# A change to a kernel

A Trainium2 kernel in raw Bass. Each change is traced through the code before it is run; then its result is given, and at the end why.

## The inputs

From the reference program:

~~~python
D_MODEL = 1024
BATCH = 1
SEQ = 256
DEPTH = 2
DEC_BATCH = 8
DEC_SEQ = 1
PAST_LEN = 2048
PAGE_SIZE = 128
N_MIXERS = 2
N_RET_LAYERS = (DEPTH + 1) // 2
N_GLA_LAYERS = DEPTH // 2
RET_HEADS = 4
RET_DK = D_MODEL // RET_HEADS
RET_DV = 2 * RET_DK
RET_CHUNK = 64
ROPE_BASE = 10000.0
GLA_HEADS = 4
GLA_DK = D_MODEL // (2 * GLA_HEADS)
GLA_DV = D_MODEL // GLA_HEADS
GLA_RANK = 16
GLA_TAU = 16.0
GLA_CHUNK = 16
N_EXPERTS = 64
TOP_K = 8
N_GROUPS = 8
TOPK_GROUPS = 4
D_EXPERT = D_MODEL // 4
D_SHARED = D_EXPERT
ROUTED_SCALE = 2.5
MOE_BLOCK = 128
EPS = 1e-6
kernel_name = "hybrid_retnet_gla_moe_adaln_step"
_drawn_inputs = setup_inputs
def setup_inputs(seed: int = 0) -> dict:
    key = jax.random.key(seed)
    ks = iter(jax.random.split(key, 40))
    def nrm(shape, scale):
        return jax.random.normal(next(ks), shape, jnp.float32) * scale
    def gain(shape):
        return 1.0 + nrm(shape, 0.02)
    D = D_MODEL
    ret_w = 2 * RET_HEADS * RET_DK + 2 * RET_HEADS * RET_DV
    gla_w = 2 * GLA_HEADS * GLA_DK + 2 * GLA_HEADS * GLA_DV
    return {
        "x_prompt": nrm((BATCH, SEQ, D), 1.0),
        "x_sample": nrm((DEC_BATCH, DEC_SEQ, D), 1.0),
        "state_ret": nrm((N_RET_LAYERS, DEC_BATCH, RET_HEADS, RET_DK, RET_DV), 0.1),
        "state_gla": nrm((N_GLA_LAYERS, DEC_BATCH, GLA_HEADS, GLA_DK, GLA_DV), 0.1),
        "c_prompt": nrm((BATCH, D), 1.0),
        "c_sample": nrm((DEC_BATCH, D), 1.0),
        "ret_w_in": nrm((N_RET_LAYERS, D, ret_w), D ** -0.5),
        "ret_norm_g": gain((N_RET_LAYERS, RET_HEADS * RET_DV)),
        "ret_w_out": nrm((N_RET_LAYERS, RET_HEADS * RET_DV, D), (RET_HEADS * RET_DV) ** -0.5),
        "gla_w_in": nrm((N_GLA_LAYERS, D, gla_w), D ** -0.5),
        "gla_w_a1": nrm((N_GLA_LAYERS, D, GLA_RANK), D ** -0.5),
        "gla_w_a2": nrm((N_GLA_LAYERS, GLA_RANK, GLA_HEADS * GLA_DK), GLA_RANK ** -0.5),
        "gla_b_a": nrm((N_GLA_LAYERS, GLA_HEADS * GLA_DK), 0.1),
        "gla_norm_g": gain((N_GLA_LAYERS, GLA_HEADS * GLA_DV)),
        "gla_w_out": nrm((N_GLA_LAYERS, GLA_HEADS * GLA_DV, D), (GLA_HEADS * GLA_DV) ** -0.5),
        "ada_w": nrm((DEPTH, D, 6 * D), 0.5 * D ** -0.5),
        "ada_b": nrm((DEPTH, 6 * D), 0.02),
        "norm_mix_g": gain((DEPTH, D)),
        "norm_ffn_g": gain((DEPTH, D)),
        "moe_w_router": nrm((DEPTH, D, N_EXPERTS), D ** -0.5),
        "moe_router_bias": nrm((DEPTH, N_EXPERTS), 0.01),
        "moe_w_gate": nrm((DEPTH, N_EXPERTS, D, D_EXPERT), D ** -0.5),
        "moe_w_up": nrm((DEPTH, N_EXPERTS, D, D_EXPERT), D ** -0.5),
        "moe_w_down": nrm((DEPTH, N_EXPERTS, D_EXPERT, D), D_EXPERT ** -0.5),
        "sh_w_gate": nrm((DEPTH, D, D_SHARED), D ** -0.5),
        "sh_w_up": nrm((DEPTH, D, D_SHARED), D ** -0.5),
        "sh_w_down": nrm((DEPTH, D_SHARED, D), D_SHARED ** -0.5),
        "final_norm_g": gain((D,)),
    }
def setup_inputs(seed=0):
    import zlib
    import numpy as np
    out = dict(_drawn_inputs(seed))
    spreads = {}
    factors = {'ret_norm_g': 2.702, 'gla_norm_g': 5.946, 'final_norm_g': 3.088}
    for name, (base, spread) in spreads.items():
        noise = np.random.default_rng([zlib.crc32(name.encode()), seed]).standard_normal(out[name].shape)
        drawn = base * np.exp(spread * noise) if base else spread * noise
        out[name] = __import__('jax').numpy.asarray(drawn.astype(out[name].dtype))
    for name, factor in factors.items():
        out[name] = (out[name] * factor).astype(out[name].dtype)
    return out
~~~

## The kernel

This version passes the check below. Parts that the changes do not touch are left out, as marked.

~~~python
import concourse.bass as bass
import numpy as np
from concourse import mybir
from contextlib import ExitStack
F32 = mybir.dt.float32
BF16 = mybir.dt.bfloat16
I32 = mybir.dt.int32
ALU = mybir.AluOpType
ACT = mybir.ActivationFunctionType
AX = mybir.AxisListType
P = 128
D = 1024
DC = D // P
TP = 256
NS = 8
T = TP + NS
# ... lines 17 to 20 left out
RH, RDK, RDV = 4, 256, 512
# ... lines 22 to 24 left out
NE, TOPK, NG, TOPG = 64, 8, 8, 4
DE = D // 4
# ... lines 27 to 32 left out
TT = 3
# ... lines 34 to 44 left out
HEAVY = 7
HEAVY_TILE = [(0, 0, 64), (1, 64, 32), (2, 96, 32)]
HEAVY_BLOCKS = [(0, 0), (0, 32), (1, 64), (2, 96)]
# ... lines 48 to 59 stand in the diff
        a0, a1 = TAB[name]
        t[:, a0:a1] = np.asarray(a, np.float32).reshape(P, a1 - a0)
    half = RDK // 2
# ... lines 63 to 65 left out
    put("cos", np.cos(ang.astype(np.float64)))
    put("sin", np.sin(ang.astype(np.float64)))
    lg = np.log1p(-np.power(2.0, -5.0 - np.arange(RH)))
    i, j = np.arange(TP)[None, :], np.arange(P)[:, None]
    put("decay", np.stack([np.where(i >= j, np.exp(lg[h] * (i - j)), 0.0) for h in range(RH)], 1))
    jj = np.arange(TP).reshape(2, P).T
    put("kdec", np.stack([np.exp(lg[h] * (TP - 1 - jj)) for h in range(RH)], 2))
    q, r = np.arange(P)[:, None], np.arange(P)[None, :]
    put("causal", q <= r)
    put("ident", q == r)
    put("before", q < r)
    put("ones", np.ones((P, P)))
    put("pick", np.arange(P)[:, None] % COPY == np.arange(NS)[None, :])
    put("own", np.arange(6)[None, :] // 3 == np.arange(P)[:, None] // CAP)
    put("own4", np.arange(12)[None, :] // 3 == np.arange(P)[:, None] // 32)
    g = np.arange(NG)
    put("gtri", np.tile((g[None, :] < g[:, None]).reshape(1, -1), (P, 1)))
    put("iota", np.tile(np.arange(NE + 1)[None], (P, 1)))
    put("valid", np.stack([np.arange(P) < n for _, n in TOKENS], 1))
    put("row", np.stack([TP - np.arange(P), P - np.arange(P), np.maximum(ABSENT - 2 * np.arange(P), 0)], 1))
    return t
GAMMA = [float(1.0 - 2.0 ** (-5.0 - h)) for h in range(RH)]
class Chain:
    def __init__(self, sem):
        self.sem, self.n = sem, 0
    def link(self, eng, ins):
        self.n += 1
        ins.then_inc(self.sem, 1)
        eng.wait_ge(self.sem, self.n)
class Core:
    pass
def build(nc, inp, out):
    ctx = ExitStack()
    with ctx:
        k = Core()
        k.nc, k.inp, k.out = nc, inp, out
# ... lines 102 to 114 left out
        k.sem = lambda name: k.mine.append(nc.alloc_semaphore(name=name)) or k.mine[-1]
        k.ring = sb("ring", RING * SLOT)
        k.tab = sb("tab", TABW)
# ... lines 118 to 122 left out
        k.rstd = sb("rstd", RH * T)
# ... lines 124 to 130 left out
        k.h_rows = [nc.dram_tensor(f"h_rows{layer}", (ABSENT, D), F32, kind="Internal").ap() for layer in range(DEPTH)]
        k.condT = sb("condT", DC * 32)[:, :].rearrange("p (c s) -> p c s", c=DC)
        k.ps = ctx.enter_context(nc.psum_tensor("ps", [P, 8, 512], F32))
        k.const = lambda name: k.tab[:, TAB[name][0]:TAB[name][1]]
        k.ident = k.const("ident")
        k.ones = k.const("ones")
# ... lines 137 to 163 left out
def plan_loads(inp):
    plan = []
    def moe(layer):
        what = f"shared{layer}"
        for name in ("sh_w_gate", "sh_w_up", "sh_w_down"):
            w = inp[name][layer]
            plan.append((what, w.rearrange("(k p) n -> p k n", p=P)))
        for r in range(ROUNDS):
            for name, e in ROUND:
                plan.append((f"moe{layer}", inp[name][layer][r * EPI + e].rearrange(ROWS.format("p"), p=P)))
    def condition(g):
        w = inp["ada_w"][g // 6][:, g % 6 * D:(g % 6 + 1) * D].rearrange("(p k) n -> p k n", k=DC)
# ... lines 176 to 179 left out
    for t in range(24):
        col = IN_ORDER[t] if t < 16 else t
        plan.append(("ret_in", inp["ret_w_in"][0][:, col * 256:(col + 1) * 256].rearrange("(k p) n -> p k n", k=DC)))
        if t in CONDITION_AFTER:
            condition(CONDITION_AFTER[t])
        for i in STATES_AT.get(t, []):
            b, pair = divmod(i, 2)
            plan.append(("ret_state", inp["state_ret"][0, b, 2 * pair:2 * pair + 2]
                         .rearrange("h (c p) n -> p (h c) n", p=P)))
    for half in range(2):
        for h in range(RH):
            plan.append(("ret_out", inp["ret_w_out"][0][h * RDV:(h + 1) * RDV, half * 512:(half + 1) * 512]
# ... lines 192 to 196 left out
    for t, col in enumerate(GLA_ORDER):
        plan.append(("gla_in", inp["gla_w_in"][0][:, col * 256:(col + 1) * 256].rearrange("(k p) n -> p k n", k=DC)))
        if t in GLA_STATES_AT:
            i = GLA_STATES_AT[t]
            plan.append(("gla_state", inp["state_gla"][0, 2 * i:2 * i + 2].rearrange("b h p n -> p (b h) n")))
    condition(GLA_MID)
    for half in range(2):
        for j in range(2):
            plan.append(("gla_out", inp["gla_w_out"][0][j * 512:(j + 1) * 512, half * 512:(half + 1) * 512]
# ... lines 206 to 209 left out
    plan.append(("final_gain", inp["final_norm_g"].rearrange("(p k n) -> p k n", p=1, k=1).to_broadcast([P, 2, D])))
# ... lines 211 to 222 left out
def load_until(k, sp, last):
    while k.issued < min(last, len(k.plan)):
        n = k.issued
        src = k.plan[n][1]
        if n >= RING:
            sp.wait_ge(k.ring_free[n % RING], n // RING)
        sp.dma_start(slot(k, n, src.shape[2]), src).then_inc(k.ring_full[n % RING], 16)
        k.issued += 1
def load_router(k, sp, layer):
    wr, bias = router_weights(k)
    sp.dma_start(wr, k.inp["moe_w_router"][layer].rearrange("(c p) e -> p c e", p=P)).then_inc(k.router[layer], 16)
    sp.dma_start(bias, k.inp["moe_router_bias"][layer:layer + 1, :].to_broadcast([P, NE]))\
# ... lines 235 to 242 left out
class Setup:
    def __init__(self, k, sq, tmp, root):
        self.k, self.sq, self.tmp, self.root = k, sq, tmp, root
        (self.s_tab, self.s_x, self.s_vec, self.s_cond, self.s_silu, self.s_ct, self.s_vt, self.s_xt, self.s_cc,
         self.s_vc, self.s_xc) = (k.sem(f"setup_{n}") for n in (
             "tables_loaded", "x_loaded", "vectors_loaded", "cond_loaded", "cond_silu", "cond_transposed",
             "vectors_transposed", "x_transposed", "cond_out", "vectors_out", "x_out"))
        self.s_sq, self.s_sum, self.s_ms, self.s_rt, self.s_gain, self.s_h, self.s_samples = (
            k.sem(f"norm00_{n}") for n in ("squared", "summed", "meansq", "root", "gains", "chunk", "samples"))
        sc = k.scratch
        self.xn = sc[:, 0:TT * D].rearrange("p (t d) -> p t d", t=TT)
        self.vn = sc[:, 3072:3072 + 2 * P].rearrange("p (t d) -> p t d", t=2)
        self.cn = sc[0:NCOND, 3400:3400 + D]
    def sync(self, sp):
# ... lines 257 to 263 stand in the diff
        at = 0
        for name, rows in (("ada_b", 96), ("norm_mix_g", 16), ("norm_ffn_g", 16), ("ret_norm_g", 16),
                           ("gla_norm_g", 8), ("final_norm_g", 8), ("gla_b_a", 4)):
            src = inp[name]
# ... lines 268 to 271 left out
    def scalar(self, act):
# ... lines 273 to 275 left out
        for c in range(DC):
            act.wait_ge(self.s_xc, c + 1)
            nc.scalar.activation(self.sq[:, c, :], k.x[:, c, :], ACT.Square).then_inc(self.s_sq, 1)
# ... lines 279 to 286 left out
    def tensor(self, pe):
        k, nc = self.k, self.k.nc
        cn_c = self.cn.rearrange("s (q c) -> s q c", c=DC)
        pe.wait_ge(self.s_tab, 16)
        pe.wait_ge(self.s_silu, 1)
        for c in range(DC):
            mm = nc.tensor.transpose(k.ps[:, 6, c * NCOND:(c + 1) * NCOND], cn_c[:, :, c], k.ident[0:NCOND, 0:NCOND])
        mm.then_inc(self.s_ct, 1)
        pe.wait_ge(self.s_x, 16 * TT)
        for c in range(DC):
            if c >= 4:
                pe.wait_ge(self.s_xc, c - 3)
            for t, (t0, n) in enumerate(TOKENS):
                mm = nc.tensor.transpose(k.ps[:, c % 4, t0:t0 + n], self.xn[0:n, t, c * P:(c + 1) * P],
                                         k.ident[0:n, 0:n])
            mm.then_inc(self.s_xt, 1)
        pe.wait_ge(self.s_vec, 16 * 7)
        for t, rows in ((0, 128), (1, 36)):
            mm = nc.tensor.transpose(k.ps[:, 7, t * P:t * P + rows], self.vn[0:rows, t, :], k.ident[0:rows, 0:rows])
        mm.then_inc(self.s_vt, 1)
        for c in range(DC):
            pe.wait_ge(self.s_sq, c + 1)
            mm = nc.tensor.matmul(k.ps[:, 5, 0:T], k.ones, self.sq[:, c, :], start=(c == 0), stop=(c == DC - 1))
        mm.then_inc(self.s_sum, 1)
    def vector(self, v):
        k, nc = self.k, self.k.nc
        k.dve.link(v, nc.vector.memset(k.condT, 0.0))
        v.wait_ge(self.s_tab, 16)
        nc.vector.tensor_copy(k.ident16[:, :], k.ident)
        nc.vector.tensor_copy(k.pick16[:, :], k.const("pick"))
        nc.vector.tensor_copy(k.before16[:, :], k.const("before"))
        nc.vector.tensor_copy(k.ones16[:, :], k.ones)
        nc.vector.tensor_copy(k.row16[:, 0:TT], k.const("row"))
# ... lines 320 to 328 left out
        nc.vector.tensor_scalar(self.tmp, k.ps[:, 5, 0:T], 1.0 / D, EPS, ALU.mult, ALU.add).then_inc(self.s_ms, 1)
# ... lines 330 to 343 left out
def cond_products(k, pe, out, loads):
    for i, n in enumerate(loads):
# ... lines 346 to 361 left out
    to = bass.ds(group * 8, 8)
# ... lines 363 to 369 left out
class Norm:
    def __init__(self, k, layer, which, sq, tmp, root, bank, summed=False):
        self.k, self.layer, self.which = k, layer, which
        self.summed, self.sums_at = summed, k.ps[:, bank, 0:T]
        self.sq, self.tmp, self.root = sq, tmp, root
        self.s_ms, self.s_rt, self.s_prod, self.s_step = (k.sem(f"norm{layer}{which}_{n}") for n in (
            "meansq", "root", "scaled", "vector_step"))
        other = ("chunk", "samples") if summed else ("squared", "summed")
        self.s_h, self.s_samples = self.s_sq, self.s_sum = tuple(k.sem(f"norm{layer}{which}_{n}") for n in other)
    def square(self, act, c):
        return self.k.nc.scalar.activation(self.sq[:, c, :], self.k.x[:, c, :], ACT.Square).then_inc(self.s_sq, 1)
# ... lines 381 to 392 left out
    def sum(self, pe, c, turn=0):
        pe.wait_ge(self.s_sq, DC * turn + c + 1)
# ... lines 395 to 397 left out
    def vector(self, v, turn=0):
        k, nc, layer, which = self.k, self.k.nc, self.layer, self.which
# ... lines 400 to 407 left out
        nc.vector.tensor_scalar(self.tmp, self.sums_at, 1.0 / D, EPS, ALU.mult, ALU.add).then_inc(self.s_ms, 1)
# ... lines 409 to 444 left out
OUT_HALF = 4
LATE_BANK = 2
def retention(k):
    nc, inp, out = k.nc, k.inp, k.out
# ... lines 449 to 464 left out
    on = area(2 * 1024).rearrange("p (b j n) -> p b j n", b=2, j=2)
# ... lines 466 to 479 left out
    squares = q_flat.rearrange("p (c t) -> p c t", c=DC)
    late_rows = k_flat[:, 0:512].rearrange("p (b n) -> p b n", b=2)
    loads, n_out = k.places["ret_in"], k.places["ret_out"]
# ... lines 483 to 485 left out
    cos, sin = k.const("cos"), k.const("sin")
    first = Setup(k, squares, tmp[:, 0], tmp[:, 1])
    (s_rot, s_qk, s_vc, s_row, s_crt, s_mod, s_sp, s_v3t, s_v3c, s_v3, s_bc, s_out, s_new, s_q, s_qz, s_sil) = (
        k.sem(f"ret_{n}") for n in (
# ... lines 490 to 493 left out
    tr, trs, s_at, s_o, s_st, s_ont = (k.sem(f"ret_{n}") for n in (
        "tokens_first", "keys_first", "scores", "heads", "state", "normed_transposed"))
    c_v, c_k, c_at, c_on, c_st, c_vo = (k.sem(f"ret_{n}") for n in (
        "values_out", "keys_out", "scores_out", "normed", "state_out", "heads_out"))
# ... lines 498 to 504 stand in the diff
    unit = lambda u: (u // 4, u % 4)
    qz4 = qz.rearrange("p (c b s) -> p c b s", c=DC, b=NS)
# ... lines 507 to 510 left out
    def units_at(t):
        return range(UNITS_FROM[t], UNITS_FROM[t + 1]) if t in STATES_AT else []
    with nc.Block() as block:
# ... lines 514 to 519 stand in the diff
            load_until(k, sp, groups[LATE][-1] + 1 + RING)
        @block.tensor
        def _(pe):
# ... lines 523 to 531 left out
            def project(t, m, bank, chunk_ready=None, chunks=range(DC)):
                w = slot(k, loads[t], 256)
# ... lines 534 to 539 left out
            def sample_values(h):
# ... lines 541 to 545 left out
                for c in range(4):
                    mm = nc.tensor.transpose(k.ps[0:COPIES, 6, c * P:(c + 1) * P], v3[:, 4 * h + c, :], k.ident)
# ... lines 548 to 555 left out
            def read(b):
# ... lines 557 to 559 left out
                for c in range(2):
                    for h in range(RH):
# ... lines 562 to 565 left out
            first.tensor(pe)
            pe.wait_ge(first.s_cc, 1)
            products(0)
            pe.wait_ge(first.s_vc, 1)
# ... lines 570 to 572 left out
            pe.wait_ge(first.s_samples, 1)
            for t in range(16):
                wait_slot(k, pe, loads[t])
                if 2 <= t:
# ... lines 577 to 579 left out
                    elif copied < 12:
# ... lines 581 to 586 left out
                project(t, 0, 2 * (t % 2), first.s_h if t == 0 else None)
# ... lines 588 to 591 left out
                project(t, 1, 2 * (t % 2) + 1).then_inc(k.ring_free[loads[t] % RING], 1)
# ... lines 593 to 597 left out
            for t in range(first_gate, last_step + 1):
                wait_slot(k, pe, loads[t])
# ... lines 600 to 614 left out
                mm.then_inc(k.ring_free[loads[t] % RING], 1)
# ... lines 616 to 646 left out
            def heads(h):
# ... lines 648 to 658 left out
                if h == RH - 1:
                    pe.wait_ge(c_st, 2 * h)
                pe.wait_ge(c_k, min(h + 2, RH))
                pe.wait_ge(c_at, min(h + 2, RH))
# ... lines 663 to 667 left out
            def normed(h):
# ... lines 669 to 671 left out
                else:
                    pe.wait_ge(s_sv, RH)
                for j in range(2):
                    for c in range(4):
                        mm = nc.tensor.transpose(k.ps[:, 6 + c // 2, (c % 2) * TP + j * P:(c % 2) * TP + (j + 1) * P],
                                                 on[:, h % 2, j, c * P:(c + 1) * P], k.ident)
                mm.then_inc(s_ont, 1)
            def sample_heads():
                pe.wait_ge(s_son, 1)
                for c in range(4):
                    mm = nc.tensor.transpose(k.ps[:, 6, c * P:(c + 1) * P], on_s[:, c * P:(c + 1) * P], k.ident)
                mm.then_inc(s_sot, 1)
            def product(half, n, h):
                w = slot(k, n_out[RH * half + h], 512)
                for c in range(4):
                    m = n % OUT_HALF
                    mm = nc.tensor.matmul(k.ps[:, out_bank(n), 0:T], w[:, c, m * P:(m + 1) * P], vo[:, 4 * h + c, :],
                                          start=(h == 0 and c == 0), stop=(h == RH - 1 and c == 3))
                return mm
            def first_half(h, outs):
                wait_slot(k, pe, n_out[h])
                pe.wait_ge(c_vo, 4 * h + 4)
                for n in outs:
                    mm = product(0, n, h)
                    if h == RH - 1 and n < OUT_HALF - 1:
                        mm.then_inc(s_half, 1)
# ... lines 698 to 711 left out
            pe.wait_ge(c_v, RH)
            first_half(0, (0, 1))
            pe.wait_ge(c_st, 2 * RH)
            first_half(0, (2, 3)).then_inc(k.ring_free[n_out[0] % RING], 1)
            normed(3)
            for h in range(1, RH):
# ... lines 718 to 723 stand in the diff
            pe.wait_ge(c_on, 2 * RH)
            for n in range(OUT_HALF, DC):
                for h in range(RH):
                    mm = product(1, n, h)
                    if n == DC - 1:
                        mm.then_inc(k.ring_free[n_out[RH + h] % RING], 1)
                    elif h == RH - 1:
                        mm.then_inc(s_half, 1)
# ... lines 732 to 743 stand in the diff
            def store(g, bank=6):
                v.wait_ge(s_crt, g + 1)
                cond_store(k, g // 6, g % 6, k.ps[:, bank]).then_inc(s_mod, 1)
            def rotate(t):
                wait_used(k, v, loads[t])
# ... lines 749 to 751 left out
                for j, (a, b) in enumerate(((x1, cos), (x2, sin), (x1, sin), (x2, cos))):
# ... lines 753 to 772 left out
                    v.wait_ge(s_out, 2 * u + c + 1)
                    nc.vector.scalar_tensor_tensor(state(u)[:, c, :], state(u)[:, c, :], GAMMA[h], outer[:, c, :],
                                                   ALU.mult, ALU.add).then_inc(s_new, 1)
            first.vector(v)
            store(0)
            store(1)
            v.wait_ge(s_mod, FIRST)
            first.modulate_samples(v)
            link(nc.vector.memset(v3, 0.0))
            for t in range(16):
                if t - 1 in CONDITION_AFTER:
                    store(CONDITION_AFTER[t - 1])
# ... lines 785 to 801 left out
            def keys(h):
# ... lines 803 to 805 left out
                for j in range(2):
                    ins = nc.vector.tensor_scalar(kn[:, h % 2, j, :], k.ps[:, 2, j * TP:(j + 1) * TP],
                                                  k.const("kdec")[:, j * RH + h:j * RH + h + 1], None, ALU.mult)
# ... lines 809 to 812 left out
                elif h == 0:
                    v.wait_ge(s_new, 2 * UNITS)
                dec = k.const("decay")[:, h * TP:(h + 1) * TP]
# ... lines 816 to 842 left out
            def sample_rows():
# ... lines 844 to 846 left out
                for h in range(RH):
# ... lines 848 to 853 left out
            def sample_heads_out():
                v.wait_ge(s_sot, 1)
                heads_t = k.ps[:, 6, :].rearrange("p (c n) -> p c n", c=4)
                for h in range(RH):
# ... lines 858 to 863 left out
                    if h < RH - 1:
# ... lines 865 to 880 left out
            for n in range(DC):
                if n == OUT_HALF - 1:
                    wait_used(k, v, n_out[RH - 1])
                elif n == DC - 1:
                    wait_used(k, v, n_out[2 * RH - 1])
                else:
                    v.wait_ge(s_half, n + 1 if n < OUT_HALF else n)
                ps = k.ps[:, out_bank(n), :]
                nc.vector.tensor_tensor(keep, ps[:, TP:T], g1[:, n, 1:NCOND], ALU.mult).then_inc(s_add, 1)
                nc.vector.scalar_tensor_tensor(k.x[:, n, 0:TP], ps[:, 0:TP], g1[:, n, 0:1], k.x[:, n, 0:TP],
                                               ALU.mult, ALU.add)
# ... lines 892 to 898 stand in the diff
            def rows_out(g, rows=cond_rows):
                wait_used(k, act, groups[g][-1])
                if g >= 2:
# ... lines 902 to 911 left out
            first.scalar(act)
            rows_out(0)
            rows_out(1)
            first.modulate(act)
# ... lines 916 to 918 left out
            for t in range(16):
# ... lines 920 to 923 left out
                if 4 <= t < 12:
                    wait_used(k, act, loads[t])
# ... lines 926 to 932 left out
            for t in range(first_gate, last_step + 1):
                for u in units_at(t):
                    outers(u)
                wait_used(k, act, loads[t])
# ... lines 937 to 977 left out
            for c in range(DC):
                act.wait_ge(s_x, c + 1)
                if c == 0:
                    act.wait_ge(c_out, 16 * 2 * RH)
                nc.scalar.activation(squares[:, c, :], k.x[:, c, :], ACT.Square).then_inc(s_sq, 1)
# ... lines 983 to 985 left out
        def _(pool):
# ... lines 987 to 1001 left out
            for h in range(RH):
# ... lines 1003 to 1006 left out
            pool.wait_ge(c_out, 16 * 2 * RH)
            pool.wait_ge(c_vo, 4 * RH)
# ... lines 1009 to 1019 left out
def gla(k):
    nc, inp, out = k.nc, k.inp, k.out
# ... lines 1022 to 1045 left out
    on = on_flat.rearrange("p (b j n) -> p b j n", b=2, j=2)
# ... lines 1047 to 1065 left out
    squares = qk_flat.rearrange("p (c t) -> p c t", c=DC)
    loads, n_out, states = k.places["gla_in"], k.places["gla_out"], k.places["gla_state"]
# ... lines 1068 to 1070 left out
    (s_w, s_low, s_lowc, s_z, s_zc, s_qk, s_abs, s_exp, s_ln, s_cum, s_edge, s_f, s_e) = (
        k.sem(f"gla_{n}") for n in (
            "gate_weights", "low_rank", "low_rank_out", "logits", "logits_out", "copied", "absolute",
            "exp", "log", "cumulated", "edges", "factors", "decayed"))
    s_row, s_crt, s_mod = (k.sem(f"gla_mod_{n}") for n in ("rows_out", "transposed", "out"))
    (s_sp, s_v3t, s_v3c, s_v3, s_bc, s_out, s_new, s_q, s_qz, s_sil) = (k.sem(f"gla_{n}") for n in (
        "sample_values_placed", "sample_values_transposed", "sample_values_out", "sample_values_split",
        "values_spread", "outer", "state_new", "read", "queries_spread", "gate_silu"))
    tr, s_at, s_st, s_o, s_ont = (k.sem(f"gla_{n}") for n in (
        "tokens_first", "scores", "states", "heads", "normed_transposed"))
    c_v, c_k, c_a, c_s1, c_s2, c_on, c_vo = (k.sem(f"gla_{n}") for n in (
        "values_out", "keys_out", "scores_out", "state_mid_out", "state_out", "normed", "heads_out"))
# ... lines 1083 to 1089 stand in the diff
    flat = lambda a: a.rearrange("p c t -> p (c t)")
    first_gate = 8
    def state(b, h):
        return slot(k, states[b // 2], GDV)[:, GH * (b % 2) + h, :]
    with nc.Block() as block:
        @block.sync
        def _(sp):
            sp.dma_start(a1, inp["gla_w_a1"][0].rearrange("(c p) r -> p c r", p=P)).then_inc(s_w, 16)
            sp.dma_start(a2, inp["gla_w_a2"][0]).then_inc(s_w, 16)
            load_until(k, sp, groups[GLA_LATE][-1] + 1)
            sp.wait_ge(s_v3, GH)
            load_router(k, sp, 1)
            load_until(k, sp, groups[GLA_LATE][-1] + 1 + RING)
# ... lines 1103 to 1132 left out
        def _(pe):
            def project(t, m, bank, chunks=range(DC)):
                w = slot(k, loads[t], 256)
# ... lines 1136 to 1139 left out
            def sample_values(h):
# ... lines 1141 to 1145 left out
                for c in range(2):
                    mm = nc.tensor.transpose(k.ps[0:COPIES, 6, c * P:(c + 1) * P], v3[:, 2 * h + c, :], k.ident)
# ... lines 1148 to 1225 left out
            for t in range(first_gate):
                wait_slot(k, pe, loads[t])
# ... lines 1228 to 1230 left out
                project(t, 1, 2 * (t % 2) + 1).then_inc(k.ring_free[loads[t] % RING], 1)
# ... lines 1232 to 1237 left out
                elif t == 1:
# ... lines 1239 to 1248 left out
            for g, bs in enumerate(GLA_SAMPLES_AT):
# ... lines 1250 to 1254 left out
                wait_slot(k, pe, loads[t])
# ... lines 1256 to 1260 left out
                project(t, 0, 0, halves[1]).then_inc(s_half, 1)
# ... lines 1262 to 1275 left out
                project(t, 1, 1, halves[1]).then_inc(k.ring_free[loads[t] % RING], 1)
# ... lines 1277 to 1290 left out
            for h in range(GH):
# ... lines 1292 to 1296 left out
                for c in (2 * h, 2 * h + 1):
                    for n in range(4):
                        mm = product(0, n, c)
                        if c == 7 and n < 3:
                            mm.then_inc(s_half, 1)
                if h % 2:
# ... lines 1303 to 1308 stand in the diff
            for n in range(4, DC):
                if GLA_OUT_BANK[n] == GLA_MID_BANK:
                    pe.wait_ge(s_mod, 2)
                for c in range(8):
                    mm = product(1, n, c)
                    if n == DC - 1 and c == 3:
                        mm.then_inc(k.ring_free[n_out[2] % RING], 1)
                mm.then_inc(s_half if n < DC - 1 else k.ring_free[n_out[3] % RING], 1)
# ... lines 1317 to 1330 stand in the diff
            def store(i, bank):
                v.wait_ge(s_crt, i + 1)
                g = order[i]
# ... lines 1334 to 1360 left out
            def keys(h):
# ... lines 1362 to 1365 left out
                nc.vector.tensor_tensor(att[:, h % 2], k.ps[:, 5, TP:2 * TP].rearrange("p (j n) -> p j n", j=2),
                                        k.const("causal").unsqueeze(1).to_broadcast([P, 2, P]),
# ... lines 1368 to 1435 left out
            for h in range(GH):
                for j in range(2):
                    nc.vector.tensor_tensor_scan(z[:, h, j * P:(j + 1) * P], k.ones, ez[:, h, j * P:(j + 1) * P], 0.0,
# ... lines 1439 to 1484 left out
            for n in range(DC):
                if n == 3:
                    wait_used(k, v, n_out[1])
                elif n == DC - 1:
                    wait_used(k, v, n_out[3])
                else:
                    done += 1
                    v.wait_ge(s_half, done)
                ps = k.ps[:, GLA_OUT_BANK[n], :]
                nc.vector.tensor_tensor(keep, ps[:, TP:T], g1[:, n, 1:NCOND], ALU.mult).then_inc(s_add, 1)
                nc.vector.scalar_tensor_tensor(k.x[:, n, 0:TP], ps[:, 0:TP], g1[:, n, 0:1], k.x[:, n, 0:TP],
                                               ALU.mult, ALU.add)
# ... lines 1497 to 1503 stand in the diff
        @block.scalar
        def _(act):
# ... lines 1506 to 1513 left out
            def copies(t):
                wait_used(k, act, loads[t])
                for m in range(2):
# ... lines 1517 to 1519 left out
                    elif t < 6:
# ... lines 1521 to 1559 left out
            def silu(g, m):
                if m:
                    wait_used(k, act, loads[first_gate + g])
                else:
                    act.wait_ge(s_half, g + 1)
# ... lines 1565 to 1625 left out
            for c in range(DC):
                act.wait_ge(s_x, c + 1)
                nc.scalar.activation(squares[:, c, :], k.x[:, c, :], ACT.Square).then_inc(s_sq, 1)
# ... lines 1629 to 1642 left out
def final_small(k, pe, small):
    for c in range(DC):
        k.nc.tensor.matmul(k.ps[0:NS, 0, 0:1], small[:, c, :], k.ones[:, 0:1], start=(c == 0), stop=(c == DC - 1))
def final(k, sums):
    nc, out = k.nc, k.out
    s_ms, s_rt, s_rs, s_half, s_scaled, s_small, s_st = (k.sem(f"y_{n}") for n in (
        "meansq", "root", "rstd", "half_rows", "samples_scaled", "samples", "stored"))
    y = k.scratch[:, 0:TT * D].rearrange("p (t d) -> p t d", t=TT)
    scaled = k.scratch[:, TT * D:TT * D + D]
    meansq, root, rstd = (k.scratch[:, (TT + 1) * D + 4 * i:(TT + 1) * D + 4 * i + TT] for i in range(3))
    n_gain = k.stage["final_gain"]
    gain = slot(k, n_gain, D)[:, 0, :]
    with nc.Block() as block:
# ... lines 1656 to 1665 left out
        def _(v):
            nc.vector.scalar_tensor_tensor(meansq[:, 0:2], sums[:, 0:2], EPS, sums[:, 2:4], ALU.add, ALU.add)
            k.dve.link(v, nc.vector.memset(meansq[:, 2:3], 1.0))
            nc.vector.tensor_scalar(meansq[0:NS, 2:3], k.ps[0:NS, 0, 0:1], 1.0 / D, EPS, ALU.mult, ALU.add)\
# ... lines 1670 to 1674 left out
            for t in range(2):
                for half in range(2):
                    cols = slice(half * 512, (half + 1) * 512)
                    nc.vector.scalar_tensor_tensor(y[:, t, cols], k.ps[:, 2 + 2 * t + half, :], rstd[:, t:t + 1],
                                                   gain[:, cols], ALU.mult, ALU.mult).then_inc(s_half, 1)
# ... lines 1680 to 1685 left out
        def _(sp):
            for t in range(2):
                for half in range(2):
                    cols = slice(half * 512, (half + 1) * 512)
                    sp.wait_ge(s_half, 2 * t + half + 1)
                    sp.dma_start(out["y_prompt"][0, t * P:(t + 1) * P, cols], y[:, t, cols]).then_inc(s_st, 16)
            sp.wait_ge(s_st, 16 * 5)
def experts(k, layer):
    nc, inp = k.nc, k.inp
# ... lines 1695 to 1702 left out
    PAIRS = EPI // 2
    LAST = ROUNDS - 1
# ... lines 1705 to 1712 left out
    xtok = area(PAIRS * D).rearrange("p (b d) -> p b d", b=PAIRS)
# ... lines 1714 to 1716 left out
    xg_of = lambda p: xg[:, p] if p < PAIRS else spare[:, 0:D].rearrange("p (c n) -> p c n", c=DC)
    xtok_of = lambda p: xtok[:, p] if p < PAIRS else spare[:, D:2 * D]
    sh_silu = sc[:, at[0]:at[0] + FC * T].rearrange("p (m t) -> p m t", m=FC)
    sh_hid = sc[:, at[0] + FC * T:at[0] + 2 * FC * T].rearrange("p (m t) -> p m t", m=FC)
    silu = area((PAIRS + 1) * DE).rearrange("p (b f) -> p b f", b=PAIRS + 1)
    hid = area((PAIRS + 1) * DE).rearrange("p (b f) -> p b f", b=PAIRS + 1)
    hid_t = area((PAIRS + 1) * DE).rearrange("p (b m s) -> p b m s", b=PAIRS + 1, m=FC)
    hot4 = area(TT * P // 2).bitcast(BF16).rearrange("p (t s) -> p t s", t=TT)
    eye_w4 = area(TT * EW4 // 2 + 1).bitcast(BF16)[:, 0:TT * EW4].rearrange("p (t n) -> p t n", t=TT)
    own4 = area(TT * 12).rearrange("p (t n) -> p t n", t=TT)
    third_parts = k.tab[:, 0:3 * D // 2].bitcast(BF16).rearrange("p (s d) -> p s d", s=3)
    assert TAB["decay"][1] >= 3 * D // 2
    row_area = area(PAIRS * 3 * D // 2)
    row_parts = row_area.bitcast(BF16).rearrange("p (b s d) -> p b s d", b=PAIRS, s=3)
    parts_of = lambda p: row_parts[:, p] if p < PAIRS else third_parts
    token_rows = row_area.rearrange("p (t d) -> p t d", t=TT)
    rest = area(2 * 512).rearrange("p (b n) -> p b n", b=2)
    acc = area(DC * T).rearrange("p (c t) -> p c t", c=DC)
    w_parts = area(TT * NE * 3 // 2).bitcast(BF16).rearrange("p (t e s) -> p t e s", t=TT, e=NE)
    own = area(PAIRS * TT * 6).rearrange("p (b t n) -> p b t n", b=PAIRS, t=TT)
# ... lines 1737 to 1746 left out
    best = area(TT * NG * 8).rearrange("p (t g n) -> p t g n", t=TT, g=NG)
    beats = area(TT * NG * NG).rearrange("p (t g n) -> p t g n", t=TT, g=NG)
    ties = w_rest.rearrange("p t (g n) -> p t g n", g=NG)
    gscore = area(TT * NG).rearrange("p (t g) -> p t g", t=TT)
    gmask = area(TT * NG).rearrange("p (t g) -> p t g", t=TT)
# ... lines 1752 to 1764 left out
    taken, ordered, limits_of = (area(8) for _ in range(3))
# ... lines 1766 to 1770 left out
    squares = acc
# ... lines 1772 to 1780 left out
    ident, ones, iota = k.ident, k.ones, k.const("iota")
    slot_number = iota[:, 1:1 + CAP]
# ... lines 1783 to 1785 left out
    s_frow, s_fcrt, s_fmod = (k.sem(f"{tag}_mod_{n}") for n in ("rows_out", "transposed", "out"))
    s_log, s_sig, s_sc, s_rk, s_ch, s_nat, s_natc, s_kept = (k.sem(f"{tag}_{n}") for n in (
        "logits", "scores", "scores_token_major", "ranks", "chosen", "token_major",
        "token_major_out", "rows_stored"))
    s_shs, s_shg, s_shh, s_shd, s_shx, s_eye, s_rkc, s_w0 = (k.sem(f"{tag}_{n}") for n in (
# ... lines 1791 to 1793 left out
    routed = [sem for sem in k.mine[early:] if sem is not s_eye]
    s_got, x_row = k.gathered[layer]
    (s_hot, s_idx, s_idxc, s_gat, g_even, g_odd, s_ht, s_htc, s_own, s_sil, s_hid, s_hidt, s_hidtc, s_dn,
     s_rhi, s_rest, s_mid, s_part, s_scat, s_add, s_count) = (k.sem(f"{tag}_{n}") for n in (
# ... lines 1798 to 1801 left out
    s_keep = k.sem(f"{tag}_sample_add")
    if layer == 0:
        nxt = Norm(k, 1, 0, squares, rest[:, 0, 0:T], rest[:, 1, 0:T], bank=SUM_BANK)
    else:
        s_final = k.sem(f"{tag}_final_rows_then_small_squares")
    h_done = k.sem(f"{tag}_heavy_step")
    H_GATE_UP, H_SLOTS, H_DOWN = 1, 2, 3
    x_gu_load, x_dn_load = k.sem(f"{tag}_extra_gate_up_loaded"), k.sem(f"{tag}_extra_down_loaded")
# ... lines 1810 to 1832 left out
    def fetch_rows(pool, p, sem, rows=rows_at):
        pool.indirect_dma_start(xtok_of(p), None, h_rows[:, :],
                                bass.IndirectOffsetOnAxis(ap=rows[:, p:p + 1], axis=0),
                                bounds_check=ABSENT - 1, oob_is_err=False).then_inc(sem, 16)
# ... lines 1837 to 1880 left out
    with nc.Block() as block:
# ... lines 1882 to 1990 left out
        def spread(pe, r, late=0, n=PAIRS, behind=None):
            d = done_tiles(r, late)
            pe.wait_ge(s_htc, r + 1)
            for c in range(DC):
                if c % 4 == 0:
                    pe.wait_ge(s_part, 2 * (d + n) - 1 + c // 4)
                pe.wait_ge(s_add, DC * (r + 1) + c - 1)
# ... lines 1998 to 2005 left out
        def x_rows(pe, c):
            pe.wait_ge(s_add, DC * (LAST + 1) + c + 1)
# ... lines 2008 to 2015 left out
        def pe_round(pe, r, late=0):
            first, last = isinstance(r, int) and r == 0, isinstance(r, int) and r == LAST
# ... lines 2018 to 2053 left out
            if not last:
                if not first:
                    pe.wait_ge(s_add, DC * r + DC)
# ... lines 2057 to 2195 left out
        def take(eng, r, b, copy, sem, late=0):
            for p in range(tiles(r)):
                eng.wait_ge(s_gat, 2 * done_tiles(r, late) + 2 * p + b + 1)
                copy(xg_of(p)[:, 4 * b:4 * b + 4, :].rearrange("p c n -> p (c n)"), k.ps[:, b, :]).then_inc(sem, 1)
# ... lines 2200 to 2275 left out
        def _(v):
# ... lines 2277 to 2333 left out
            link(nc.vector.tensor_scalar(w_sum[:, 0, :, 0], k.const("valid"), -1.0, 1.0, ALU.mult, ALU.add))
# ... lines 2335 to 2348 left out
            def add_spread(r):
                v.wait_ge(s_add, DC * (r + 1))
                for c in range(DC):
                    v.wait_ge(s_scat, DC * r + c + 1)
                    nc.vector.tensor_tensor(acc[:, c, :], acc[:, c, :], k.ps[:, c % 2, 0:T], ALU.add).then_inc(s_add, 1)
# ... lines 2354 to 2383 left out
            def round_(r, late=0, beside=None):
                first, last = isinstance(r, int) and r == 0, isinstance(r, int) and r == LAST
# ... lines 2386 to 2419 left out
                if last:
                    v.wait_ge(s_add, DC * (r + 1))
# ... lines 2422 to 2449 left out
            v.sem_inc(s_add, DC)
# ... lines 2451 to 2466 left out
            for c in range(DC):
                v.wait_ge(s_scat, DC * LAST + c + 1)
                add_last(c, k.ps[:, c % 2, 0:T], DC + c).then_inc(s_add, 1)
# ... lines 2470 to 2472 left out
        def _(act):
            def token_rows_out(t, n):
# ... lines 2475 to 2481 left out
                else:
                    act.dma_start(h_rows[0:2 * NS, :].rearrange("(s n) d -> s n d", n=2),
                                  token_rows[0:n, t, :].unsqueeze(1).to_broadcast([n, 2, D])).then_inc(s_kept, 16)
# ... lines 2485 to 2513 left out
            def round_(r, late=0):
                first, last = isinstance(r, int) and r == 0, isinstance(r, int) and r == LAST
# ... lines 2516 to 2571 left out
            if layer == 0:
                for c in range(DC):
                    act.wait_ge(s_add, DC * (LAST + 1) + c + 1)
# ... lines 2575 to 2586 left out
    k.mine[:] = [sem for sem in k.mine if sem not in routed]
    (x_hot, x_idx, x_idxc, x_gat, x_ht, x_got, x_tok, x_gu, x_sil, x_hid, x_hidt, x_hidtc, x_dn, x_hi,
     x_rest, x_part, x_scat, x_add, x_step, x_own, x_go, x_keep) = (k.sem(f"{tag}_extra_{n}") for n in (
# ... lines 2590 to 2593 left out
    if layer:
        x_final = k.sem(f"{tag}_extra_final_rows_then_small_squares")
# ... lines 2596 to 2766 left out
def kernel(**inputs):
# ... lines 2768 to 2770 left out
    arrays, inp, out = {}, {}, {}
    for name in _INS + ["tables"]:
        a = np.ascontiguousarray(tables() if name == "tables" else inputs[name])
        arrays[f"in_{name}"] = a
        inp[name] = nc.dram_tensor(f"in_{name}", a.shape, mybir.dt.from_np(a.dtype), kind="ExternalInput").ap()
# ... lines 2776 to 2780 left out
~~~

## The check

Each version is built for the chip and then run in the instruction-level simulator with its race detector on. The run must end, and the outputs must be finite and agree with the reference within bounds. A version can fail by a data race, a semaphore race, a deadlock, NaN or inf, wrong values, a read of memory that it has not written, or a refusal by the build. The simulator fills memory that was never written with NaN and refuses most reads of bytes that still belong to an earlier tile.

## Change 1, to the kernel above

~~~diff
--- before.py
+++ after.py
@@ -48,12 +48,12 @@
 LIGHT_BLOCKS = [(e, 32 * e) for e in range(EPI)]
 TAB = {}
 _at = 0
-for _name, _w in (("cos", T), ("sin", T), ("decay", RH * TP), ("kdec", 2 * RH), ("causal", P), ("ident", P),
-                  ("before", P), ("ones", P), ("pick", NS), ("own", 6), ("own4", 12), ("gtri", NG * NG),
-                  ("iota", NE + 1), ("valid", TT), ("row", TT)):
+for _name, _w in (("ident", P), ("before", P), ("ones", P), ("pick", NS), ("row", TT), ("cos", T), ("sin", T),
+                  ("decay", RH * TP), ("kdec", 2 * RH), ("causal", P), ("own", 6), ("own4", 12),
+                  ("gtri", NG * NG), ("iota", NE + 1), ("valid", TT)):
     TAB[_name] = (_at, _at + _w)
     _at += _w
-TABW = _at
+TABW, TAB_FIRST = _at, TAB["cos"][0]
 def tables():
     t = np.zeros((P, TABW), np.float32)
     def put(name, a):
@@ -257,7 +257,7 @@
         k, inp = self.k, self.k.inp
         sp.dma_start(self.cn[0:1, :], inp["c_prompt"]).then_inc(self.s_cond, 16)
         sp.dma_start(self.cn[1:NCOND, :], inp["c_sample"]).then_inc(self.s_cond, 16)
-        sp.dma_start(k.tab[:, :], inp["tables"]).then_inc(self.s_tab, 16)
+        sp.dma_start(k.tab[:, 0:TAB_FIRST], inp["tables"][:, 0:TAB_FIRST]).then_inc(self.s_tab, 16)
         for t, (t0, n) in enumerate(TOKENS):
             src = inp["x_prompt"][0, t0:t0 + n] if t < 2 else inp["x_sample"].rearrange("b o d -> (b o) d")
             sp.dma_start(self.xn[0:n, t, :], src).then_inc(self.s_x, 16)
@@ -498,7 +498,8 @@
     s_var, s_rt, s_nrm, s_or, s_svar, s_srt, s_snrm, s_son, s_sot, s_sg, s_sv = (k.sem(f"ret_{n}") for n in (
         "variance", "root", "scales", "sample_rows", "sample_variance", "sample_root", "sample_scales",
         "sample_normed", "sample_transposed", "sample_gained", "sample_heads_out"))
-    s_half, s_add, s_x, s_sq = (k.sem(f"ret_{n}") for n in ("projected", "sample_add", "residual_added", "squared"))
+    s_half, s_add, s_x, s_sq, s_total = (k.sem(f"ret_{n}") for n in (
+        "projected", "sample_add", "residual_added", "squared", "squares_added"))
     s_ldb = [k.stored[f"ret_sample_state_stored{b}"] for b in range(8)]
     c_out = k.stored["ret_state_stored"]
     UNITS = 2 * len(states)
@@ -514,6 +515,8 @@
         @block.sync
         def _(sp):
             first.sync(sp)
+            load_until(k, sp, loads[1] + 1)
+            sp.dma_start(k.tab[:, TAB_FIRST:], inp["tables"][:, TAB_FIRST:]).then_inc(first.s_tab, 16)
             load_until(k, sp, groups[LATE][-1] + 1)
             sp.wait_ge(s_ont, RH)
             load_router(k, sp, 0)
@@ -718,6 +721,8 @@
                 first_half(h, range(OUT_HALF)).then_inc(k.ring_free[n_out[h] % RING], 1)
             def norm_sum(c):
                 pe.wait_ge(s_sq, c + 1)
+                if c == 0:
+                    pe.wait_ge(s_total, DC - 3)
                 return nc.tensor.matmul(k.ps[:, 0, 0:T], k.ones, squares[:, c, :], start=(c == 0), stop=(c == DC - 1))
             for h in range(RH):
                 wait_slot(k, pe, n_out[RH + h])
@@ -732,12 +737,10 @@
                 if n == OUT_HALF + 1:
                     pe.wait_ge(s_x, n)
                     products(LATE)
-                    for c in range(n):
-                        norm_sum(c)
+                elif n == OUT_HALF + 2:
                     transposes(LATE, late_rows, bank=LATE_BANK)
-                elif n > OUT_HALF + 1:
-                    norm_sum(n - 1)
-            norm_sum(DC - 1)
+            for c in (0, DC - 2, DC - 1):
+                norm_sum(c)
         @block.vector
         def _(v):
             link = lambda ins: k.dve.link(v, ins)
@@ -892,7 +895,13 @@
                 v.wait_ge(s_add, n + 1)
                 nc.vector.tensor_tensor(k.x[:, n, TP:T], keep, k.x[:, n, TP:T], ALU.add).then_inc(s_x, 1)
                 v.wait_ge(s_x, n + 1)
-                if n == OUT_HALF + 1:
+                if 1 <= n - 1 < DC - 2:
+                    v.wait_ge(s_sq, n)
+                    if n > 2:
+                        v.wait_ge(s_total, n - 2)
+                    nc.vector.tensor_tensor(squares[:, 0, :], squares[:, 0, :], squares[:, n - 1, :], ALU.add)\
+                        .then_inc(s_total, 1)
+                if n == OUT_HALF + 2:
                     store(LATE, bank=LATE_BANK)
         @block.scalar
         def _(act):
@@ -1083,7 +1092,8 @@
     s_var, s_rt, s_nrm, s_or, s_svar, s_srt, s_snrm, s_son, s_sot, s_sg, s_sv = (k.sem(f"gla_{n}") for n in (
         "mean_square", "root", "scales", "sample_rows", "sample_mean_square", "sample_root", "sample_scales",
         "sample_normed", "sample_transposed", "sample_gained", "sample_heads_out"))
-    s_half, s_add, s_x, s_sq = (k.sem(f"gla_{n}") for n in ("projected", "sample_add", "residual_added", "squared"))
+    s_half, s_add, s_x, s_sq, s_total = (k.sem(f"gla_{n}") for n in (
+        "projected", "sample_add", "residual_added", "squared", "squares_added"))
     s_stb = [k.stored[f"gla_sample_state_stored{i}"] for i in range(4)]
     c_out = k.stored["gla_state_stored"]
     qz4 = qz.rearrange("p (h b s) -> p h b s", h=GH, b=NS)
@@ -1303,6 +1313,8 @@
                     mm.then_inc(k.ring_free[n_out[h // 2] % RING], 1)
             def norm_sum(c):
                 pe.wait_ge(s_sq, c + 1)
+                if c == 0:
+                    pe.wait_ge(s_total, DC - 3)
                 return nc.tensor.matmul(k.ps[:, 0, 0:T], k.ones, squares[:, c, :], start=(c == 0), stop=(c == DC - 1))
             for n in n_out[2:4]:
                 wait_slot(k, pe, n)
@@ -1317,14 +1329,11 @@
                 if n == 5:
                     pe.wait_ge(s_x, 4)
                     cond_products(k, pe, k.ps[:, 1], groups[GLA_LATE])
-                    for c in range(5):
-                        norm_sum(c)
+                elif n == 6:
                     pe.wait_ge(s_row, 2)
                     cond_transpose(k, k.ps[:, 2], cond_rows[:, 0]).then_inc(s_crt, 1)
-                elif n == 6:
-                    norm_sum(5)
-            norm_sum(6)
-            norm_sum(7)
+            for c in (0, DC - 2, DC - 1):
+                norm_sum(c)
         @block.vector
         def _(v):
             link = lambda ins: k.dve.link(v, ins)
@@ -1497,7 +1506,13 @@
                 v.wait_ge(s_add, n + 1)
                 nc.vector.tensor_tensor(k.x[:, n, TP:T], keep, k.x[:, n, TP:T], ALU.add).then_inc(s_x, 1)
                 v.wait_ge(s_x, n + 1)
-                if n == 5:
+                if 1 <= n - 1 < DC - 2:
+                    v.wait_ge(s_sq, n)
+                    if n > 2:
+                        v.wait_ge(s_total, n - 2)
+                    nc.vector.tensor_tensor(squares[:, 0, :], squares[:, 0, :], squares[:, n - 1, :], ALU.add)\
+                        .then_inc(s_total, 1)
+                if n == 6:
                     store(2, 2)
                     v.wait_ge(s_mod, 3)
                     cond_gains(k, 1, 1)
~~~

### Trace

1. Hunks in order.
- `TAB` order changes. `ident, before, ones, pick, row` come first, `cos` starts the rest, and `TAB_FIRST = TAB["cos"][0]`.
- `Setup.sync` loads only `k.tab[:, 0:TAB_FIRST]`, adding 16 to `s_tab`.
- Retention gains semaphore `s_total`.
- Its SP queue gains `load_until(k, sp, loads[1] + 1)` and a DMA of `k.tab[:, TAB_FIRST:]` that adds 16 more to `first.s_tab`.
- Its PE `norm_sum` waits for `s_total` at c == 0. The late transposes move to n == 6, and only chunks 0, 6 and 7 are summed into bank 0.
- Its DVE adds chunks 1 to 5 into `squares[:, 0]` and stores LATE at n == 6.
- - GLA gets the same four changes: `s_total`, the `norm_sum` wait, the moved transpose into bank 2, and the DVE adds with `store(2, 2)` at n == 6.

2. Table layout. The widths are ident 128, before 128, ones 128, pick 8 and row 3, so `TAB_FIRST` = 395. Then cos takes 395..659, sin 659..923, decay 923..1947, kdec 1947..1955 and causal 1955..2083. `put` uses `TAB[name]`, so the host array follows the new order. The multiset of widths is unchanged, so the space is too. The experts alias `third_parts = k.tab[:, 0:3 * D // 2]`, which is columns 0..1536. The assert `TAB["decay"][1] >= 3 * D // 2` gives 1947 >= 1536 and holds.

3. Does that alias now cover something live? It covers ident, before, ones, pick and row, as well as cos, sin and part of decay. In the old order cos 0..264, sin 264..528 and decay 528..1552 filled columns 0..1536, all of them dead by the expert phase. Now `k.ident` at 0..128 and `k.ones` at 256..384 lie inside. `experts` sets `ident, ones, iota = k.ident, k.ones, ...`, and `final_small` later reads `k.ones[:, 0:1]`. `parts_of(p)` gives `third_parts` for p >= PAIRS, so the third tile's row parts would overwrite ident and ones in layer 0. GLA then uses `k.ident` for transposes and `k.ones` for sums. That is a second, serious fault if the third tile is used. The heavy or extra path with its `n`/`tiles(r)` argument is what would use it, and its lines are left out. The moment of this fault is late: no earlier than the expert phase of layer 0.

4. Early reads of the first part. PE after `pe.wait_ge(self.s_tab, 16)` reads ident. DVE after its own wait copies ident, pick, before, ones and row. All five names lie in columns 0..395, so the first DMA covers them.

5. Reads of the second part. `rotate(t)` starts with `wait_used(k, v, loads[t])` and then multiplies by `cos` and `sin`, which are columns 395..923. Who writes them? Only the new DMA, with `.then_inc(first.s_tab, 16)`. For `s_tab` to show that all of its bytes have landed, a reader has to see it at 32. The diff adds no wait for 32. Could an unprinted line hold one? Before the change `s_tab` received a single increment of 16, and a wait for 32 would have hung a kernel that passes. An unprinted wait on `s_tab` is therefore at most 16, which the first DMA meets.

6. Could another chain order it? `wait_used` for `loads[0]` follows PE's matmul, which follows `ring_full` of that load. SP issues the load of `loads[1]` before the table DMA and the later loads after it. The Trainium skill's DMA page says completion is not FIFO per issuing engine and that only the full semaphore count shows that data has landed. The semaphore of a load issued before the table DMA proves nothing about the table. For t = 0 and 1 the loads precede the table DMA in issue order. The first rotate thus reads cos and sin with nothing ordering it after the DMA's write. This is a missing ordering on every schedule.

7. Does the shared semaphore race as well? PE and DVE wait for 16 while a second DMA can add to the same counter. Each DMA climbs in up to 16 parts, so two in flight can mix to make 16. Is the second issued only after those waits? `load_until` waits on `ring_free` only for n >= RING. The shapes give four loads of 2048 floats per condition group, so with two groups ahead `loads[1]` is perhaps load 9. The start of the plan and the value of RING are left out. If RING <= 9, SP waits for a slot freed by `products(0)`, which follows `s_cc`, which DVE raises after its own `s_tab` wait, and both waits are ordered. If RING is larger, they are not. A semaphore race is possible and not settled by printed lines.

8. Retention adds. The condition `1 <= n - 1 < DC - 2` holds for n = 2..6, five trips. At n = 2, `s_sq >= 2` covers chunks 0 and 1 and the add makes `s_total` 1. At n = 3, `s_sq >= 3` and `s_total >= 1` hold chunk 2 and the previous sum. At n = 6, `s_sq >= 6` and `s_total >= 4` precede the add of chunk 5, giving 5. PE waits for DC - 3 = 5. Chunks 6 and 7 wait for `s_sq` 7 and 8. The total is all eight chunks, once each. Both operands and the output are fp32 in SBUF on the same partitions, which is legal for VectorE.

9. Can those waits close a cycle? DVE at n = 2 needs ACT's square of chunk 1. ACT needs `s_x >= 2`, reached by DVE at n = 1, and `c_out` at 128, a count of state stores. The new DVE wait rests on those stores, and no printed line makes them need DVE at n >= 2. PE's `s_total` wait sits after its last product, so DVE's projection waits are already fed. No cycle shows.

10. Late transposes. PE runs `products(LATE)` at n = 5 and transposes at n = 6, before the products of n = 7. DVE's `store(LATE)` at n = 6 comes after `s_x` 7, which needs only output 6. In GLA, PE's `s_row` wait of 2 likewise follows product 6, and `store(2, 2)` waits for `s_crt` 3. Bank maps `out_bank` and `GLA_OUT_BANK` are left out, so bank 2 cannot be checked further. The GLA adds repeat the counts of step 8.

11. Weighing. The unwaited table DMA is certain and is met at the first rotate, early in retention. The mixed count on `s_tab` may be met earlier, but depends on RING. The overwritten ident and ones come far later. The forecast is a data race on `k.tab` columns 395 onward, between the second table DMA and VectorE's cos/sin reads.

Verdict before the run: it fails with a data race (chance of passing: 2 in 100).

### Result

The version failed with a semaphore race.

~~~text
SemaphoreRace: SP (I-75) increments semaphore 145:setup_tables_loaded from 16 to 32 and is not ordered after DVE (I-1546)'s wait for it >= 16, which can be met by SP (I-54) (incremented it to 16) and also by this update: on hardware the wait may pass after either.
~~~

## Trying a fix

Step 7 found this fault: SP's I-75, the tail-table DMA, raises semaphore 145 from 16 to 32, unordered after DVE I-1546's wait for 16. A separate semaphore cures it, and a DVE wait before rotation closes step 5's gap. Step 3's alias moves to `TAB_FIRST`.

~~~diff
--- before.py
+++ after.py
@@ -499,4 +499,5 @@
         "variance", "root", "scales", "sample_rows", "sample_variance", "sample_root", "sample_scales",
         "sample_normed", "sample_transposed", "sample_gained", "sample_heads_out"))
+    s_rest_tab = k.sem("ret_rest_of_tables_loaded")
     s_half, s_add, s_x, s_sq, s_total = (k.sem(f"ret_{n}") for n in (
         "projected", "sample_add", "residual_added", "squared", "squares_added"))
@@ -517,5 +518,5 @@
             first.sync(sp)
             load_until(k, sp, loads[1] + 1)
-            sp.dma_start(k.tab[:, TAB_FIRST:], inp["tables"][:, TAB_FIRST:]).then_inc(first.s_tab, 16)
+            sp.dma_start(k.tab[:, TAB_FIRST:], inp["tables"][:, TAB_FIRST:]).then_inc(s_rest_tab, 16)
             load_until(k, sp, groups[LATE][-1] + 1)
             sp.wait_ge(s_ont, RH)
@@ -782,4 +783,5 @@
             v.wait_ge(s_mod, FIRST)
             first.modulate_samples(v)
+            v.wait_ge(s_rest_tab, 16)
             link(nc.vector.memset(v3, 0.0))
             for t in range(16):
@@ -1740,6 +1742,6 @@
     eye_w4 = area(TT * EW4 // 2 + 1).bitcast(BF16)[:, 0:TT * EW4].rearrange("p (t n) -> p t n", t=TT)
     own4 = area(TT * 12).rearrange("p (t n) -> p t n", t=TT)
-    third_parts = k.tab[:, 0:3 * D // 2].bitcast(BF16).rearrange("p (s d) -> p s d", s=3)
-    assert TAB["decay"][1] >= 3 * D // 2
+    third_parts = k.tab[:, TAB_FIRST:TAB_FIRST + 3 * D // 2].bitcast(BF16).rearrange("p (s d) -> p s d", s=3)
+    assert TAB["decay"][1] >= TAB_FIRST + 3 * D // 2
     row_area = area(PAIRS * 3 * D // 2)
     row_parts = row_area.bitcast(BF16).rearrange("p (b s d) -> p b s d", b=PAIRS, s=3)
~~~

Each table DMA now has its own count, and VectorE waits for 16 on the new one before any rotation, key or decay read. The alias spans columns 395 to 1931, below decay's end at 1947, so ident and ones survive. One semaphore is added. Left-out lines might alias `k.tab` again, read late tables on another engine, or lack semaphore room; these seem less likely than a pass. Chance of passing: 82 in 100.

The patched version passed the check.

The run confirms that the patched version passes; it was not run on a chip. The patch cures the fault: `s_tab` again has one producer, and the loads stay split. The wait on `s_rest_tab` and the moved `third_parts` were not tested alone, so neither is proven needed by the run. The wait stands a little before the first `rotate`, ahead of the `v3` memset. That "left-out lines might alias `k.tab` again" remains a guess.

## Why change 1 failed

An increment that a wait did not count but that can also meet it is safe only if ordered after that wait or after the increments that it counted; the message shows this one was neither. The Trainium skill's DMA page gives the physical basis: two DMAs in flight on one semaphore can fill a count together. Before the change, one load fed `s_tab`.

A chip could be harmed: ident, ones or row could be read before they land, and cos and sin could be stale.

The trace in hindsight. Step 7 left the reported race "possible and not settled"; step 11 then ranked the unwaited cos/sin reads first, and the verdict named a data race where the run reported a semaphore race. The only ordering offered was a `ring_free` wait, active for `if n >= RING`. RING is not printed, but no printed line ordered the increment after the wait. The ids fit no such wait: between I-54 and I-75 lie 20, matching 3 token loads, 7 vector loads and, with four loads per condition group, 10 ring loads (likely). Step 7 also said DVE raises `s_cc` after its table wait; that line is left out. The wait for 16 stands in `Setup.vector`, ahead of every rotate, so the shared count had the better claim to be met first.

Step 5's missing wait is real, though not reported. Step 3's overlay of ident and ones is a further fault in the failing layout if the third tile is used; no run reported it. In the patched version `third_parts` lies inside cos, sin and decay, and the assert now counts from `TAB_FIRST`.

To carry over. When one load is split into two DMAs, check that each has its own semaphore, or that the second's increment is ordered after every wait for the first count or after the first DMA's full increment, or that every reader waits for the total of both. Check also that the readers of the second part wait for it. When a table is reordered, recheck every alias that names its columns by number.
